# A change to a kernel

A Trainium2 kernel in raw Bass. Each change is traced through the code before it is run; then its result is given, and at the end why.

## The inputs

From the reference program:

~~~python
D_MODEL = 1024
BATCH = 1
SEQ = 512
DEPTH = 1
N_MIXERS = 2
HEAD_DIM = 64
MIX_WIDTH = 3 * D_MODEL // 4
MEM_WIDTH = D_MODEL - MIX_WIDTH
MEM_HEADS = 4
MEM_HEAD_DIM = MEM_WIDTH // MEM_HEADS
MEM_TOKENS = 256
RWKV_HEADS = MIX_WIDTH // HEAD_DIM
DECAY_LORA = 64
ICLR_LORA = 64
GATE_LORA = 128
RWKV_COLS = 3 * MIX_WIDTH + DECAY_LORA + ICLR_LORA + GATE_LORA
RWKV_IN = RWKV_COLS + MEM_WIDTH
DIFF_HEADS = MIX_WIDTH // (2 * HEAD_DIM)
DIFF_IN = 3 * MIX_WIDTH + MEM_WIDTH
D_FF = 4 * D_MODEL
N_RWKV_LAYERS = (DEPTH + N_MIXERS - 1) // N_MIXERS
N_DIFF_LAYERS = DEPTH // N_MIXERS
Q_BLOCK = 128
RMS_EPS = 1e-6
GN_EPS = 64e-5
DEPTH_2 = 2
FOX_HEADS = 8
NSA_HEADS = 8
NSA_KV_GROUPS = 2
NSA_GROUP_SIZE = NSA_HEADS // NSA_KV_GROUPS
CMP_BLOCK = 32
CMP_STRIDE = 16
SLC_BLOCK = 64
N_SELECT = 16
WINDOW = 512
POOL_WINDOWS = (2, 4, 8, 16)
POOL_GROUP = D_MODEL // len(POOL_WINDOWS)
FFN_HIDDEN = -(-8 * D_MODEL // (3 * 256)) * 256
NEG_INF = -1e30
BIG = 1e30
def setup_inputs(seed=0):
    out = dict(first_inputs(seed))
    for name, value in second_inputs(seed + 1).items():
        if name != "x":
            out[name + "_2"] = value
    return out
def setup_inputs(seed=0):
    import zlib
    import numpy as np
    out = dict(_drawn_inputs(seed))
    spreads = {}
    factors = {'mem_norm_g': 8.0,
     'mem_q_norm_g': 8.0,
     'mem_k_norm_g': 8.0,
     'rw_w2': 16.469,
     'rw_a0': 12.544,
     'rw_lnx_b': 44.094,
     'norm_ffn_g': 3.296,
     'rw_k_k': 37.716,
     'rw_k_a': 8.0,
     'rw_lnx_g': 8.0,
     'nsa_cmp_pe_2': 17.749,
     'norm_g_2': 4.953,
     'fox_b_f_2': 4.501,
     'pool_scale_2': 7.909}
    for name, (base, spread) in spreads.items():
        noise = np.random.default_rng([zlib.crc32(name.encode()), seed]).standard_normal(out[name].shape)
        drawn = base * np.exp(spread * noise) if base else spread * noise
        out[name] = jnp.asarray(drawn.astype(out[name].dtype))
    for name, factor in factors.items():
        out[name] = (out[name] * factor).astype(out[name].dtype)
    return out
~~~

## The kernel

This version passes the check below. Parts that the changes do not touch are left out, as marked.

~~~python
from collections import namedtuple
from contextlib import ExitStack
from itertools import product as pairs_of
import concourse.bass as bass
from concourse import mybir
F32 = mybir.dt.float32
F32R = mybir.dt.float32r
ALU = mybir.AluOpType
ACT = mybir.ActivationFunctionType
AX = mybir.AxisListType
P = 128
T = 512
D = 1024
KT = D // P
TT = T // P
M = 256
HD = 64
MIX = 768
PAIRS = MIX // P
LOG_DECAY = 0.6065306597126334
CH = 64
NCH = T // CH
# ... lines 23 to 38 left out
    at, out = 0, {}
# ... lines 40 to 46 left out
class Kernel:
# ... lines 48 to 65 left out
        self.ps = ctx.enter_context(nc.psum_tensor("psum", [P, 8, BANK], F32))
# ... lines 67 to 87 left out
        def columns(w, c0=0):
# ... lines 89 to 128 left out
    def load_panels(self, sp, until):
        until = min(until, self.n_panels)
        start = 0
        for name, n, view, kind in self.phases:
            lo, hi = max(self.loaded, start), min(until, start + n)
# ... lines 134 to 212 left out
    for at in range(done, n):
# ... lines 214 to 218 left out
        self.sem, self.n, self.at = f.sem(name), len(steps), {s: i for i, s in enumerate(steps)}
# ... lines 220 to 227 left out
    def wait(self, eng, name, rnd, back=0):
        eng.wait_ge(self.sem, self.n * rnd + (self.n * (1 - back) + self.at[name] + 1))
SLAB_R, SLAB_K, SLAB_V, SLAB_WA, SLAB_G, SLAB_Q = 0, 6, 12, 18, 19, 20
LEVELS = range(1, 6)
MASK_LEVEL0_T, MASK_BEFORE_T, MASK_UPTO_T = 6, 7, 8
PREP_ACT = ["k_squared", "v_still", "kk_log", "kk_root", "e_pos", "e_neg", "e_prev", "pass"]
PREP_DVE = ["cum", "k_part", "k_new", "kk_clip", "kk", "rk", "ah", "bonus", "rh_kept"]
PREP_POOL = ["mid", "mid_prev", "ends", "passes", "b", "bh", "kh", "rh"]
# ... lines 236 to 247 stand in the diff
        dve += [f"t1_{lv - 1}", f"m0_{lv}"] + ([f"t0_{lv}"] if lv < 5 else []) + [f"m1_{lv}"]
    dve += ["g", "q"]
    pool = ["below1_0", "below1_1", "inv_eye0", "inv_eye1"] + [f"below{lv}_{e}" for lv in range(2, 6) for e in both]
    return act, dve, pool, pe
FRONT = (("rw", 10), ("rw", 9), ("mem", 0), ("mem", 1)) + tuple(("rw", 3 * n + i) for i in range(3) for n in range(3))
class Front:
    def __init__(self, k, f, slab, both, mix, mixed_at):
        self.k, self.f, self.slab, self.both, self.mix = k, f, slab, both, mix
# ... lines 256 to 262 left out
        self.sums = f.sb("square_sums", [P, TT + 2])
# ... lines 264 to 283 left out
        at, size = self.next_place, 4
# ... lines 285 to 292 left out
    for table, tile, row, out in ((VEC_A, t.vec_a, ROW_A, out_a), (VEC_B, t.vec_b, ROW_B, out_b)):
# ... lines 294 to 308 left out
def front(k, t, block, scan):
    nc, ps, ins, f, slab = k.nc, k.ps, k.ins, t.f, t.slab
# ... lines 311 to 385 left out
        for lv in range(6):
# ... lines 387 to 532 left out
    def _(dve):
# ... lines 534 to 567 left out
        for s, (kind, b) in enumerate(groups):
# ... lines 569 to 609 left out
            if s == 18:
                dve.wait_ge(lora_done, 2 * PAIRS)
                scan.decay_sum(dve, 0)
            if s == 19:
                scan.new_key(dve, 0)
            if s == 20:
                scan.clip(dve, 0)
            if s == 21:
                scan.unit_key(dve, 0)
            if s == 22:
                scan.against(dve, 0)
            if s == 24:
                scan.bonus(dve, 0)
    @block.tensor
    def _(pe):
        scan.begin_pe(pe)
        pe.wait_ge(cut, 1)
        pe.wait_ge(gain_landed, 16)
# ... lines 628 to 665 left out
        for s, (kind, b) in enumerate(groups):
# ... lines 667 to 749 left out
                    last = pe.matmul(ps[rows, 3, :], k.v_mem[:, i, h * HD:(h + 1) * HD], t.probs_T[:, i, :], start=i == 0, stop=i == 1)
                last.then_inc(mixed, 1)
            if s == 20:
                pe.wait_ge(copied, heads)
                scan.key_norm(pe, 0)
            if s == 23:
                scan.bonus_sum(pe, 0)
        pe.wait_ge(placed, heads)
Scan = namedtuple("Scan", "square still root decays clip decay_sum new_key unit_key against bonus middles scaled_keys reader key_norm bonus_sum begin_act begin_dve begin_pool begin_pe main act_s dve_p pe_s state temps")
def scan_chunks(k, t, passes, mix):
    nc, ps, f, slab, lw, rate = k.nc, k.ps, t.f, t.slab, t.lw, t.rate
    cols = {n: k.col_a[:, ROW_A[n]:ROW_A[n] + PAIRS] for n in ("rw_k_k", "rw_k_a", "rw_r_k")}
    sq, rn, kk, kn, cum, mid, v_st, e_pos = (mix[:, i, :] for i in range(8))
    prev = slab[:, SLAB_WA, :]
    rk_sum, kh = sq, kn
    bh, ar, ends = t.bh, t.ar, t.ends
    ah, rh = ar[:, 0, :], ar[:, 1, :]
    def two(name, shape):
        return [t.place(f"{name}{e}", [P, *shape]) for e in range(2)]
    inv_T, rb = (two(s, [TT, CH]) for s in ("inv_T", "rb"))
    t.next_place = t.overlay
    tok = t.place("tok", [P, TT, 4, P])
    at_ab = t.next_place
    ab, inv, x = (two(s, [TT, CH]) for s in ("ab", "inv", "x"))
    at_state = at_ab + 4 * 4 * T
    at_temps = at_state + 4 * (NCH - 1) * PAIRS * HD
    temps = [nc.alloc_sbuf_tensor_at(f"close_{s}", [P, 2, T], F32, offset=at_temps + 4 * 2 * T * n) for n, s in enumerate(("rstd", "squares"))]
    state = nc.alloc_sbuf_tensor_at("close_state", [P, NCH - 1, PAIRS, HD], F32, offset=at_state)
    below, aks = two("below", [5, TT, CH]), two("aks", [TT, 2, CH])
    a_av, w_u = t.place("a_av", [P, 2, TT, P]), two("w_u", [TT, P])
    bank_x, bank_m, bank_t = ((e, e + 3) for e in range(3))
    act_s, dve_s, pool_s, pe_s = (Steps(f, n, s) for n, s in zip(
        ("act_done", "vector_done", "pool_done", "tensor_done"), main_steps()))
    act_p, dve_p, pool_p, pe_p = (Steps(f, n, s) for n, s in zip(
# ... lines 784 to 791 left out
    def on_tiles(mask):
        return mask.unsqueeze(1).broadcast_to([P, TT, CH])
# ... lines 794 to 805 left out
    def square(act, p):
        pe_p.wait(act, "rk_sum", p, 1)
        act_p.did("k_squared", act.activation(sq, blk(slab, SLAB_K + p), ACT.Square, scale=col(cols["rw_k_k"], p)))
    def still(act, p):
        pe_s.wait(act, "turn3", p, 1)
        dve_p.wait(act, "bonus", p, 1)
        act_p.did("v_still", act.copy(v_st[:], blk(slab, SLAB_V + p)))
    def root(act, p):
        dve_p.wait(act, "kk_clip", p)
        act_p.did("kk_log", act.activation(rn, rn, ACT.Ln, scale=KK_SCALE))
        act_p.wait(act, "kk_log", p)
        act_p.did("kk_root", act.activation(rn, rn, ACT.Exp, scale=-0.5, bias=k.eps[:, 2:3]))
    def decays(act, p):
        pool_p.wait(act, "mid", p)
        dve_p.wait(act, "rh_kept", p, 1)
        act_p.did("e_pos", act.activation(e_pos, mid, ACT.Exp, scale=-LOG_DECAY))
        pool_p.wait(act, "mid_prev", p)
        act_p.wait(act, "e_pos", p)
        act_p.did("e_neg", act.activation(mid, mid, ACT.Exp, scale=LOG_DECAY))
        act_p.did("e_prev", act.activation(prev, prev, ACT.Exp, scale=-LOG_DECAY))
        pool_p.wait(act, "passes", p)
        act_p.did("pass", act.activation(blk(passes, p), ends[:], ACT.Exp, scale=-LOG_DECAY))
    def clip(dve, p):
        pe_p.wait(dve, "kk_sum", p)
        dve_p.wait(dve, "kk", p, 1)
        dve_p.did("kk_clip", dve.tensor_scalar(rn, ps[:, 7, :], 1e-24, None, ALU.max))
    def decay_sum(dve, p):
        pool_p.wait(dve, "passes", p, 1)
        dve_p.did("cum", dve.tensor_tensor_scan(cum, k.restart[:], blk(lw, p), 0.0, ALU.mult, ALU.add))
    def new_key(dve, p):
        pe_s.wait(dve, "turn3", p, 1)
        pool_p.wait(dve, "kh", p, 1)
        dve_p.wait(dve, "rk", p, 1)
        dve_p.did("k_part", dve.scalar_tensor_tensor(kn, blk(rate, p), 1.0, blk(slab, SLAB_K + p), ALU.subtract, ALU.mult))
        dve_p.wait(dve, "k_part", p)
        dve_p.did("k_new", dve.scalar_tensor_tensor(kn, kn, col(cols["rw_k_a"], p), blk(slab, SLAB_K + p), ALU.mult, ALU.add))
    def unit_key(dve, p):
        act_p.wait(dve, "kk_root", p)
        pool_p.wait(dve, "b", p, 1)
        dve_p.wait(dve, "ah", p, 1)
        dve_p.did("kk", dve.scalar_tensor_tensor(kk, blk(slab, SLAB_K + p), col(cols["rw_k_k"], p), rn, ALU.mult, ALU.mult))
        pe_p.wait(dve, "kk_sum", p)
        dve_p.wait(dve, "k_new", p)
        dve_p.did("rk", dve.scalar_tensor_tensor(rk_sum[:], blk(slab, SLAB_R + p), col(cols["rw_r_k"], p), kn, ALU.mult, ALU.mult))
    def against(dve, p):
        act_p.wait(dve, "e_prev", p)
        dve_p.wait(dve, "kk", p)
        pe_s.wait(dve, "turn3", p, 1)
        dve_p.did("ah", dve.scalar_tensor_tensor(ah, kk, -1.0, prev, ALU.mult, ALU.mult))
    def bonus(dve, p):
        pe_p.wait(dve, "rk_sum", p)
        act_p.wait(dve, "v_still", p)
        dve_p.did("bonus", dve.tensor_tensor(blk(slab, SLAB_V + p), ps[:, 7, :], v_st[:], ALU.mult))
        pool_p.wait(dve, "rh", p)
        dve_p.wait(dve, "rk", p)
        dve_p.did("rh_kept", dve.tensor_tensor(blk(slab, SLAB_R + p), blk(slab, SLAB_R + p), e_pos, ALU.mult))
    def middles(pool, p):
        dve_p.wait(pool, "cum", p)
        pool_p.wait(pool, "bh", p, 1)
        pool_p.wait(pool, "kh", p, 1)
        pool_p.did("mid", pool.tensor_tensor(per_chunk(mid), per_chunk(cum), mids.broadcast_to([P, NCH, CH]), ALU.subtract))
        pool_p.wait(pool, "mid", p)
        dve_p.wait(pool, "ah", p, 1)
        pool_p.did("mid_prev", pool.tensor_tensor(prev, mid, blk(lw, p), ALU.subtract))
        act_p.wait(pool, "pass", p, 1)
        pool_p.did("ends", pool.tensor_tensor(ends[:].unsqueeze(2), per_chunk(cum)[:, 0:NCH - 1, CH - 1:CH], mids[:, 0:NCH - 1], ALU.subtract))
        pool_p.wait(pool, "ends", p)
        pool_p.did("passes", pool.tensor_tensor(ends[:].unsqueeze(2), ends[:].unsqueeze(2), mids[:, 1:NCH], ALU.add))
    def scaled_keys(pool, p):
        dve_p.wait(pool, "kk", p)
        pe_s.wait(pool, "turn3", p, 1)
        pool_p.did("b", pool.tensor_tensor(bh[:], kk, blk(rate, p), ALU.mult))
        act_p.wait(pool, "e_neg", p)
        pool_p.wait(pool, "b", p)
        pool_p.did("bh", pool.tensor_tensor(bh[:], bh[:], mid, ALU.mult))
        dve_p.wait(pool, "rk", p)
        pool_p.did("kh", pool.tensor_tensor(kh[:], kn, mid, ALU.mult))
    def reader(pool, p):
        act_p.wait(pool, "e_pos", p)
        pool_p.did("rh", pool.tensor_tensor(rh, blk(slab, SLAB_R + p), e_pos, ALU.mult))
    def key_norm(pe, p):
        act_p.wait(pe, "k_squared", p)
        dve_p.wait(pe, "bonus", p, 1)
        pe_p.did("kk_sum", pe.matmul(ps[:, 7, :], k.head_ones[:], sq, start=True, stop=True))
    def bonus_sum(pe, p):
        dve_p.wait(pe, "kk_clip", p)
        dve_p.wait(pe, "rk", p)
        pe_p.did("rk_sum", pe.matmul(ps[:, 7, :], k.head_ones[:], rk_sum[:], start=True, stop=True))
    def begin_act(act):
        act_s.begin(act)
        act_p.begin(act)
    def begin_dve(dve):
        dve_s.begin(dve)
        dve_p.begin(dve)
    def begin_pool(pool):
        pool_s.begin(pool)
        pool_p.begin(pool)
    def begin_pe(pe):
        pe_s.begin(pe)
        pe_p.begin(pe)
    def main(block, close):
        @block.scalar
        def _(act):
            def main(p, prep_next):
                def keep_tok(q):
                    pe_s.wait(act, f"turn{q}", p)
                    act_s.did(f"tok{q}", act.copy(tok[:, q, :, :], ps[:, 6 + q % 2, :].rearrange("p (n t) -> p n t", n=4)))
                def keep_x(e, lv):
                    pe_s.wait(act, f"x{e}_{lv}", p)
# ... lines 915 to 925 stand in the diff
                keep_tok(2)
                keep_tok(3)
                keep_x(0, 2)
                keep_x(1, 2)
                act_s.wait(act, "tok3", p)
                act_s.did("a_side", act.copy(a_av[:, :, :, 0:HD], tok[:, :, 0, :].rearrange("p q (e c) -> p e q c", e=2)))
                if prep_next:
                    still(act, p + 1)
                else:
                    close.keep_memory(act)
                keep_x(0, 3)
                pe_s.wait(act, "av", p)
                act_s.did("av", act.copy(a_av[:, :, :, HD:P], ps[:, 6, :].rearrange("p (e q v) -> p e q v", e=2, q=TT)))
                keep_x(1, 3)
                keep_x(0, 4)
                if prep_next:
                    root(act, p + 1)
                keep_x(1, 4)
                keep_x(0, 5)
                keep_x(1, 5)
                if prep_next:
                    decays(act, p + 1)
                for e in range(2):
                    pe_s.wait(act, f"wu{e}", p)
                    act_s.did(f"wu{e}", act.copy(w_u[e][:], ps[:, bank_t[e], :].rearrange("p (q c) -> p q c", q=TT)))
                pe_s.wait(act, "out", p)
                act_s.did("h", act.copy(by_parity(blk(rate, p)), out_halves(*OUT_H)))
                act_s.did("y", act.copy(by_parity(blk(slab, SLAB_K + p)), out_halves(*OUT_Y)))
            with act.Fori(0, PAIRS - 1) as p:
                main(p, True)
            main(PAIRS - 1, False)
            close.act(act)
        @block.vector
        def _(dve):
            def main(p, prep_next):
                def add_m(e, lv):
                    pe_s.wait(dve, f"m{e}_{lv}", p)
                    dve_s.wait(dve, f"m{e}_{lv - 1}" if lv > 1 else f"inv_T_eye{e}", p)
                    dve_s.did(f"m{e}_{lv}", dve.tensor_tensor(inv_T[e][:], low(bank_m[e]), inv_T[e][:], ALU.add))
                def add_t(e, lv):
                    pe_s.wait(dve, f"t{e}_{lv}", p)
                    dve_s.did(f"t{e}_{lv}", dve.tensor_tensor(inv[e][:], low(bank_t[e]), inv[e][:], ALU.add))
                for e in range(2):
                    pe_s.wait(dve, "b", p)
# ... lines 970 to 973 left out
                for e in range(2):
                    dve_s.did(f"rb{e}", dve.tensor_tensor(rb[e][:], twos(bank_t[e])[:, :, 1, :], mask(MASK_UPTO_T), ALU.mult))
                for e in range(2):
                    act_s.wait(dve, f"ab{e}", p)
                    dve_s.did(f"inv{e}", dve.tensor_tensor(inv[e][:], ab[e][:], mask(0), ALU.mult))
                for e in range(2):
                    pe_s.wait(dve, "k", p)
                    dve_s.did(f"aks{e}", dve.tensor_tensor(aks[e][:], twos(bank_m[e]), k.tri[:, MASK_BEFORE_T:MASK_UPTO_T + 1, :].unsqueeze(1)
                                                           .broadcast_to([P, TT, 2, CH]), ALU.mult))
                if prep_next:
                    decay_sum(dve, p + 1)
# ... lines 985 to 987 left out
                for lv in range(2, 6):
# ... lines 989 to 993 left out
                    if prep_next and lv == 2:
                        new_key(dve, p + 1)
                    if prep_next and lv == 3:
                        clip(dve, p + 1)
                    if prep_next and lv == 4:
                        unit_key(dve, p + 1)
                    if not prep_next and lv == 3:
                        k.split_low(dve, 0, 0, len(FRONT) + 1)
                if prep_next:
                    against(dve, p + 1)
                    bonus(dve, p + 1)
                pe_s.wait(dve, "out", p)
                eye = k.eye64[:].unsqueeze(1).unsqueeze(1).broadcast_to([P, 2, TT, HD])
                dve_s.did("g", dve.tensor_tensor(by_parity(blk(lw, p)), out_halves(*OUT_G), eye, ALU.add))
                dve_p.wait(dve, "rh_kept", p)
                kept = by_parity(blk(slab, SLAB_R + p))
                dve_s.did("q", dve.tensor_tensor(kept, out_halves(*OUT_Q), kept, ALU.add))
                if not prep_next:
# ... lines 1012 to 1014 left out
            with dve.Fori(0, PAIRS - 1) as p:
                main(p, True)
            main(PAIRS - 1, False)
            close.dve(dve)
        @block.gpsimd
        def _(pool):
            def main(p, prep_next, fold_last=True):
                def cut(e, lv):
                    act_s.wait(pool, f"ab{e}", p)
                    pool_s.did(f"below{lv}_{e}", pool.tensor_tensor(below[e][:, lv - 1], ab[e][:], mask(lv), ALU.mult))
# ... lines 1025 to 1029 left out
                for lv in range(2, 6):
                    for e in range(2):
                        cut(e, lv)
                    if prep_next and lv == 3:
                        middles(pool, p + 1)
# ... lines 1035 to 1038 left out
                if prep_next:
                    scaled_keys(pool, p + 1)
# ... lines 1041 to 1048 left out
        def _(pe):
            def mm(out, lhsT, rhs, start=True, stop=True):
                return pe.matmul(out, lhsT, rhs, start=start, stop=stop)
            halves = [slice(c * CH, (c + 1) * CH) for c in range(2)]
            def chunk(q, c):
                return slice(q * P + c * CH, q * P + (c + 1) * CH)
            def main(p, prep_next):
                def turn(q):
                    for n, src in enumerate((ah, bh, kh, v_st)):
                        last = pe.transpose(ps[:, 6 + q % 2, n * P:(n + 1) * P], src[:, q * P:(q + 1) * P], k.ident[:])
                    pe_s.did(f"turn{q}", last)
                def make_x(e, lv):
# ... lines 1061 to 1065 left out
                    for q in range(TT):
                        for cs in halves:
                            last = mm(ps[cs, bank_x[e], q * CH:(q + 1) * CH], below[e][cs, lv - 1, q, :], inv_T[e][cs, q, :])
                    pe_s.did(f"x{e}_{lv}", last)
                def make_m(e, lv):
                    act_s.wait(pe, f"x{e}_{lv}", p)
                    if lv == 1:
                        pool_s.wait(pe, f"inv_eye{e}", p)
                        dve_s.wait(pe, f"aks{e}", p)
                    else:
                        dve_s.wait(pe, f"t{e}_{lv - 1}", p)
                    for q in range(TT):
                        for cs in halves:
                            last = mm(ps[cs, bank_m[e], q * CH:(q + 1) * CH], inv[e][cs, q, :], x[e][cs, q, :])
                    pe_s.did(f"m{e}_{lv}", last)
                def make_t(e, lv):
                    for q in range(TT):
                        for cs in halves:
# ... lines 1084 to 1089 stand in the diff
                pool_p.wait(pe, "rh", p)
                act_s.wait(pe, "wu1", p, 1)
                for q in range(TT):
                    for e, rows, c, cs in quads:
                        last = mm(ps[cs, bank_t[e], q * P:(q + 1) * P], bh[rows, chunk(q, c)], ar[rows, :, chunk(q, c)])
# ... lines 1095 to 1111 stand in the diff
                    for e, rows, c, cs in quads:
                        last = mm(ps[cs, bank_m[e], q * P:(q + 1) * P], kh[rows, chunk(q, c)], ar[rows, :, chunk(q, c)])
                pe_s.did("k", last)
                act_s.wait(pe, "ab1", p)
                make_x(0, 1)
                make_x(1, 1)
                act_s.wait(pe, "tok0", p)
                turn(2)
                act_s.wait(pe, "tok1", p)
                turn(3)
                dve_s.wait(pe, "rb1", p)
                make_m(0, 1)
                make_t(0, 1)
                make_m(1, 1)
                for lv in range(2, 6):
                    make_x(0, lv)
                    make_t(1, lv - 1)
                    make_x(1, lv)
# ... lines 1130 to 1135 stand in the diff
                        for e in range(2):
                            for q in range(TT):
                                at = (e * TT + q) * HD
                                for cs in halves:
                                    last = mm(ps[cs, 6, at:at + HD], aks[e][cs, q, 0, :], tok[cs, q, 3, halves[e]])
                        pe_s.did("av", last)
                        if prep_next:
                            key_norm(pe, p + 1)
                if prep_next:
                    bonus_sum(pe, p + 1)
                for e in range(2):
                    act_s.wait(pe, "av", p)
                    dve_s.wait(pe, f"m{e}_5", p)
                    for q in range(TT):
# ... lines 1150 to 1155 stand in the diff
                for q in range(TT):
                    lo, hi = slice(q * CH, (q + 1) * CH), slice((TT + q) * CH, (TT + q + 1) * CH)
# ... lines 1158 to 1172 stand in the diff
            close.pe(pe)
        @block.sync
        def _(sp):
            close.load(sp)
    return Scan(square, still, root, decays, clip, decay_sum, new_key, unit_key, against, bonus, middles, scaled_keys, reader, key_norm, bonus_sum,
                begin_act, begin_dve, begin_pool, begin_pe, main, act_s, dve_p, pe_s, state, temps)
class Close:
    order = (4, 5, 0, 1, 2, 3)
    def __init__(self, k, f, slab, lw, rate, passes, out, state, temps, ar, scan, mix):
        self.k, self.slab, self.lw, self.rate, self.passes, self.out, self.scan, self.mix = k, slab, lw, rate, passes, out, scan, mix
        self.state = state
        self.rstd, self.squares = temps
        flat = ar.rearrange("p a t -> p (a t)")
        self.g2, self.mean_of, self.centre_of = flat[:, 0:MIX], flat[:, MIX:MIX + P], flat[:, MIX + P:MIX + 2 * P]
# ... lines 1187 to 1192 left out
    def fold(self, eng, p):
        def block(tile, b):
            return tile[:, b, :] if isinstance(b, int) else tile[:, bass.ds(b, 1), :].rearrange("p a t -> p (a t)")
        for tile, b, n in ((self.lw, p, NCH - 2), (self.slab, SLAB_R + p, NCH - 1)):
            here = block(tile, b)[:, CH:(n + 1) * CH].rearrange("p (c t) -> p c t", t=CH)
            yield eng.tensor_tensor(here, here, block(self.passes, p)[:, 0:n].unsqueeze(2).broadcast_to([P, n, CH]), ALU.mult)
    def load(self, sp):
        self.scan.pe_s.wait(sp, "turn3", PAIRS - 1)
        sp.dma_start(self.g2, self.k.ins["rw_g2"][0]).then_inc(self.landed, 16)
        self.k.load_panels(sp, self.k.first_panel["w_out"] + 4)
    def tables(self, pool):
        self.scan.pe_s.wait(pool, "turn3", PAIRS - 1)
# ... lines 1205 to 1217 left out
    def keep_memory(self, act):
        self.scan.dve_p.wait(act, "rh_kept", PAIRS - 1)
        act.copy(self.out[:, PAIRS:KT, :], self.slab[:, SLAB_Q:SLAB_Q + 2, :])
        self.k.split_high(act, 0, 0, len(FRONT) + 1)
    def pe(self, pe):
        ps, slab, lw, state = self.k.ps, self.slab, self.lw, self.state
# ... lines 1224 to 1242 left out
        self.scan.act_s.wait(pe, "av", PAIRS - 1)
        for i in range(2):
            self.gate(pe, i)
        self.scan.act_s.wait(pe, "y", PAIRS - 1)
# ... lines 1247 to 1306 left out
    def root(self, act, p):
# ... lines 1308 to 1314 left out
    def dve(self, dve):
        ps, slab, rate, state = self.k.ps, self.slab, self.rate, self.state
        def chunk(n):
            return rate[:, 0:PAIRS, n * CH:(n + 1) * CH]
        def add(i):
# ... lines 1320 to 1322 left out
            dve.tensor_tensor(y, ps[:, 2 + p, CH:T], y, ALU.add).then_inc(self.added, 1)
# ... lines 1324 to 1335 left out
        self.scan.act_s.wait(dve, "y", PAIRS - 1)
# ... lines 1337 to 1363 left out
class MixOperand:
# ... lines 1365 to 1368 left out
        self.hi, self.lo = (k.nc.alloc_sbuf_tensor_at(f"mix_{name}", [P, KT, T], F32R, offset=at + size * n) for n, name in enumerate(("high", "low")))
        self.high, self.low = f.sem("mix_high"), f.sem("mix_low")
    def high_of(self, act, b):
        act.copy(self.hi[:, b, :], self.mix[:, b, :]).then_inc(self.high, 1)
    def low_of(self, dve, b):
        dve.wait_ge(self.high, self.order.index(b) + 1)
        dve.tensor_tensor(self.lo[:, b, :], self.mix[:, b, :], self.hi[:, b, :], ALU.subtract).then_inc(self.low, 1)
    def halves(self, b, at=slice(None)):
# ... lines 1377 to 1379 left out
def rwkv_block(k, mix, mixed_at, mix_parts):
    with Phase(k, "rwkv") as g:
        slab, both = g.sb("slab", [P, 22, T]), g.sb("lw_rate", [P, 2 * PAIRS, T])
        passes = g.sb("passes", [P, PAIRS, NCH - 1])
        lw, rate = both[:, 0:PAIRS, :], both[:, PAIRS:2 * PAIRS, :]
        with Phase(k, "front") as f:
            t = Front(k, f, slab, both, mix, mixed_at)
            scan = scan_chunks(k, t, passes, mix)
# ... lines 1388 to 1445 left out
    def __init__(self, k, t, g0, kinds, sums, name="stream", bank_set=lambda pos: 3 * (pos % 2)):
        self.k, self.t, self.g0, self.kinds, self.sums, self.bank_set = k, t, g0, kinds, sums, bank_set
# ... lines 1448 to 1545 left out
        per = self.kinds[pos][1] // self.counts[pos]
        at = (self.base + 2 * self.first[pos] + 2 * (i // per)) % 8 * 2 * PW + i % per * PW + m * P
        return [w[:, at:at + P] for w in self.flat]
    def bank(self, pos, n, width=HALF):
# ... lines 1550 to 1636 left out
class Turner:
    def __init__(self, t, name, tiles, aside, fine=()):
        self.tiles, self.aside = tiles, aside
# ... lines 1640 to 1650 left out
    def turn(self, pool, q, first_ready, b22_ready, b21_ready):
        r = self.tile(q)
        pool.wait_ge(*first_ready)
        pool.tensor_tensor(r[:, 4], r[:, 0], r[:, 1], ALU.subtract).then_inc(self.turned, 1)
        pool.wait_ge(*b22_ready)
        pool.wait_ge(self.turned, 4 * q + 1)
        pool.tensor_tensor(r[:, 5], r[:, 3], r[:, 4], ALU.subtract).then_inc(self.turned, 1)
        pool.tensor_tensor(r[:, 6], r[:, 3], r[:, 0], ALU.subtract).then_inc(self.turned, 1)
        pool.wait_ge(*b21_ready)
        pool.wait_ge(self.turned, 4 * q + 2)
        pool.tensor_tensor(r[:, 7], r[:, 2], r[:, 5], ALU.subtract).then_inc(self.turned, 1)
    def split_high(self, act, q, n, to, *ready):
        lo, hi = self.groups(q)[n]
        for wait in ready:
            act.wait_ge(*wait)
        if hi > 4:
            act.wait_ge(self.turned, 4 * q + hi - 4)
        if lo == 0:
            act.copy(self.aside[:, 0, q, :], self.tile(q)[:, 0, :])
            lo = 1
        act.copy(to[:, lo - 1:hi - 1, :], self.tile(q)[:, lo:hi, :]).then_inc(self.high, 1)
    def split_low(self, dve, q, n, to, to_high):
        lo, hi = self.groups(q)[n]
        dve.wait_ge(self.high, self.first(q) + n + 1)
        if lo == 0:
            dve.tensor_tensor(self.aside[:, 1, q, :], self.tile(q)[:, 0, :], self.aside[:, 0, q, :], ALU.subtract)
            lo = 1
# ... lines 1678 to 1691 left out
        self.quads, at = place("quads", [P, 2, 4, HALF], F32, mix_at)
        self.part, at = place("part", [P, T], F32, at)
        self.sums, at = place("sums", [P, 3, 4, P], F32, at)
        if at > attention_from:
            raise ValueError(f"the feed-forward layer's tiles end at {at}, the mixes' at {attention_from}")
        x, at = [], attention_from
# ... lines 1698 to 1703 left out
        odd_hi, at = place("hidden_high_odd", [P, KT, T], F32R, at)
        odd_lo, at = place("hidden_low_odd", [P, KT, T], F32R, at)
# ... lines 1706 to 1708 left out
        even_lo, at = place("hidden_low_even", [P, KT, T], F32R, at_lo)
# ... lines 1710 to 1714 left out
        self.op_hi, at = place("operand_high", [P, KT, T], F32R, attention_to)
        self.op_lo, at = place("operand_low", [P, KT, T], F32R, at)
        self.by_token, at = place("rstd_by_token", [P, TT], F32, at)
        self.total, at = place("square_total", [P, T], F32, -(-at // 32) * 32)
# ... lines 1719 to 1723 left out
        self.t, self.two, self.total = t, squares, total
# ... lines 1725 to 1746 left out
    def halves(self, b, at=slice(None)):
# ... lines 1748 to 1758 left out
        self.k, self.t, self.mix, self.sums, self.gain, self.stream, self.turner = k, t, mix, sums, gain, stream, turner
# ... lines 1760 to 1786 left out
        k, sums, stream, turner = self.k, self.sums, self.stream, self.turner
# ... lines 1788 to 1818 left out
        k, sums, stream, turner = self.k, self.sums, self.stream, self.turner
# ... lines 1820 to 1867 left out
        self.k, self.t, self.sums, self.first, self.stream, self.turner, self.next_x = k, t, sums, first, stream, turner, next_x
        self.bent, self.bent_second, self.high, self.low, self.made, self.freed, self.added = t.sems(
            "ffn", "bent", "bent_second", "high", "low", "made", "freed", "added")
        self.last = len(FFN) - 1
        self.after = stream.g0 + len(FFN)
# ... lines 1873 to 1878 left out
        at = 2 * (p % CHUNK)
# ... lines 1880 to 1933 left out
        two = self.quad(pos)[:, 0:2]
# ... lines 1935 to 1958 left out
        k, stream, sums = self.k, self.stream, self.sums
# ... lines 1960 to 2007 left out
        two = self.quad(pos)[:, 2:4]
# ... lines 2009 to 2035 left out
        k, stream, sums = self.k, self.stream, self.sums
# ... lines 2037 to 2102 left out
def attn_project(k, t, block, a, x, mid_done, ahead):
    ps, ins, g0, heads, f = k.ps, k.ins, k.first_panel["attn_in"], t.mix, t.f
# ... lines 2105 to 2110 left out
    sums = k.ones[0:FOX_H, 0:1].broadcast_to([FOX_H, T])
# ... lines 2112 to 2126 left out
    def parts_of(s):
        n, m = groups[s]
        name = ATTN_IN[n]
        if name == "doubles":
            hi, lo = ((a.ks_hi, a.ks_lo), (a.kw_hi, a.kw_lo))[m]
# ... lines 2132 to 2163 left out
        for rows in halves:
# ... lines 2165 to 2191 left out
        def columns(bank, w, m, width, first=False):
# ... lines 2193 to 2337 left out
    def _(dve):
# ... lines 2339 to 2343 left out
        for s, (n, m) in enumerate(groups):
# ... lines 2345 to 2368 left out
            if s in parted:
# ... lines 2370 to 2372 left out
                for rows, hi, to in parts_of(s)[1]:
                    dve.tensor_tensor(to, raw_of(s)[rows], hi, ALU.subtract).then_inc(low, 1)
# ... lines 2375 to 2397 left out
class Compressed:
# ... lines 2399 to 2419 left out
    def turn(self, pe, g):
        pe.wait_ge(self.copied, g + 1)
        for t in range(TT):
            at = slice(t * P, (t + 1) * P)
            last = pe.transpose(self.bank(g)[:, at], self.z(g)[:, at], self.k.ident[:])
        last.then_inc(self.turned, 1)
# ... lines 2426 to 2469 left out
        rows, g = slice(32 * (h % self.heads), 32 * (h % self.heads) + 32), h // self.heads
        return self.a.vc[rows, g, :], self.room[rows, 6 + g, :]
class AttentionOut:
# ... lines 2473 to 2475 left out
        self.hi, self.lo = (k.nc.alloc_sbuf_tensor_at(f"heads_{name}", [P, KT, T], F32R, offset=at + size * n) for n, name in enumerate(("high", "low")))
        self.high, self.low = f.sem("heads_high"), f.sem("heads_low")
    def high_of(self, act, b):
        act.copy(self.hi[:, b, :], self.heads[:, b, :]).then_inc(self.high, 1)
    def low_of(self, dve, b):
        dve.wait_ge(self.high, b + 1)
        dve.tensor_tensor(self.lo[:, b, :], self.heads[:, b, :], self.hi[:, b, :], ALU.subtract).then_inc(self.low, 1)
    def halves(self, b, at=slice(None)):
# ... lines 2484 to 2486 left out
class TokenSteps:
# ... lines 2488 to 2494 left out
        self.tiles = ((3, 2, 0, 1), (1, 3, 2, 0))
# ... lines 2496 to 2513 left out
        at = u % self.slots
# ... lines 2515 to 2528 left out
    def scores(self, pe, s, which=range(5)):
        a, (kind, i) = self.a, self.steps[s]
        g = i // 2
        for bank in which:
            if s:
                pe.wait_ge(self.lowered, 2 * TT * (s - 1) + self.bank_read[bank])
            for e, t in self.score_banks[bank]:
                q = (a.fq if kind == "fox" else a.nq)[:, 2 * i + e, t * P:(t + 1) * P]
                n, (at, c) = (t + 1) * P, self.s_at[e][t]
                hi, lo = {"fox": (a.fk_hi[:, 2 * i + e, 0:n], a.fk_lo[e][:, i, 0:n]), "slc": (a.ks_hi[:, g, 0:n], a.ks_lo[:, g, 0:n]),
# ... lines 2539 to 2547 left out
        a, s, e, at = self.a, u // 2, u % 2, u % self.slots
# ... lines 2549 to 2563 left out
        at = u % self.slots
# ... lines 2565 to 2575 left out
        s, at = u // 2, u % self.slots
# ... lines 2577 to 2591 left out
        at, c = u % self.slots, self.z_at[TT - 1]
# ... lines 2593 to 2595 left out
        at = u % self.slots
# ... lines 2597 to 2601 left out
    def turn(self, pe, s, i):
        n = self.n_pieces * s + i
        for u in sorted({2 * s + e for e, _, _ in self.piece_parts[i]}):
            pe.wait_ge(self.scaled, u + 1)
            pe.wait_ge(self.scaled_a, u + 1)
            pe.wait_ge(self.scaled_v, u + 1)
        if n >= 2:
            pe.wait_ge(*self.copied(n - 2))
        for e, j, c in self.piece_parts[i]:
            for t in range(j, TT):
                at = self.z_at[t] + j * P
                last = pe.transpose(self.k.ps[:, self.turn_bank + n % 2, c + (t - j) * P:c + (t - j + 1) * P],
                                    self.z(2 * s + e)[:, at:at + P], self.k.ident[:])
        last.then_inc(self.turned, 1)
    def copy_piece(self, eng, s, i):
        n = self.n_pieces * s + i
        bank, to = self.k.ps[:, self.turn_bank + n % 2, :], self.w_T[:, s % 2]
# ... lines 2619 to 2800 left out
        self.quads, _ = place("quads", [P, 3, 4, HALF], F32)
        self.sums, at_sums = place("sums", [P, 3, 4, P], F32)
# ... lines 2803 to 2816 left out
        self.before, _ = place("band_before", [P, 4, 16], F32, at_sums + 4 * 8 * P)
# ... lines 2818 to 2829 left out
class Project:
    def __init__(self, k, t, name, kts, x, gain, after):
        self.k, self.t, self.name, self.x, self.gain, self.after = k, t, name, x, gain, after
        self.chunks, at = [], 0
# ... lines 2834 to 2855 left out
        k, ps, n, x = self.k, self.k.ps, self.n, self.x
# ... lines 2857 to 2884 left out
        for h, at in enumerate(PARTS):
# ... lines 2886 to 2899 left out
        at, t = PARTS[h], self.t
# ... lines 2901 to 2929 left out
        at, k, t = PARTS[h], self.k, self.t
# ... lines 2931 to 2938 left out
    def root(self, act, h):
        at, k, t = PARTS[h], self.k, self.t
# ... lines 2941 to 2966 left out
        at, t = PARTS[h], self.t
# ... lines 2968 to 2996 left out
    def __init__(self, k, t, name, before, gain=None):
        self.k, self.t, self.before, self.gain = k, t, before, gain
# ... lines 2999 to 3002 left out
        at, t = PARTS[h], self.t
        if j == 0:
            dve.wait_ge(self.before.rooted, h + 1)
        two = t.mixed[:, 2 * j:2 * j + 2, at]
        dve.tensor_tensor(two, two, t.post[:, at].unsqueeze(1).broadcast_to([P, 2, at.stop - at.start]), ALU.mult).then_inc(self.parted, 1)
    def add_of(self, dve, h, j):
        at, x = PARTS[h], self.k.xT
        dve.wait_ge(self.parted, KT // 2 * h + j + 1)
        two = x[:, 2 * j:2 * j + 2, at]
# ... lines 3012 to 3015 left out
        at, t = PARTS[h], self.t
# ... lines 3017 to 3020 left out
        at, t = PARTS[h], self.t
# ... lines 3022 to 3059 left out
class Differences:
# ... lines 3061 to 3070 left out
    def turn(self, pool, q):
        r = self.t.pair_tiles[q % 2]
        pool.wait_ge(self.gained, 2 * q + 2)
        pool.tensor_tensor(r[:, 4], r[:, 1], r[:, 0], ALU.subtract).then_inc(self.turned, 1)
        pool.wait_ge(self.turned, 4 * q + 1)
        pool.tensor_tensor(r[:, 5], r[:, 3], r[:, 4], ALU.subtract).then_inc(self.turned, 1)
        pool.tensor_tensor(r[:, 6], r[:, 3], r[:, 1], ALU.subtract).then_inc(self.turned, 1)
        pool.wait_ge(self.turned, 4 * q + 2)
        pool.tensor_tensor(r[:, 7], r[:, 2], r[:, 5], ALU.subtract).then_inc(self.turned, 1)
# ... lines 3080 to 3087 left out
class Gated:
# ... lines 3089 to 3091 left out
        self.name, self.g0, self.last = name, k.first_panel[name], len(GATED) - 1
# ... lines 3093 to 3110 left out
        at = 2 * (p % (2 * DOWN_CHUNK))
# ... lines 3112 to 3116 left out
    def end_bank(self, o, h, m):
        turn = o if o < 2 else 2 + 2 * h + o - 2
# ... lines 3119 to 3127 left out
        for h, at in enumerate(PARTS):
# ... lines 3129 to 3183 left out
        at = 2 * DOWN_CHUNK * (c % 2) + i
# ... lines 3185 to 3245 left out
        at = self.before_end()
        self.t.owners = [[(self.gathered, at + 8)], [(self.gathered, at + 10)], [(self.gathered, at + 12)]]
    def count(self, pe, h):
        at, t = PARTS[h], self.t
# ... lines 3250 to 3365 left out
        at = PARTS[h] if h is not None else slice(0, T)
# ... lines 3367 to 3374 left out
    def root(self, act, h):
# ... lines 3376 to 3408 left out
    def scale_or_join(self, dve, pos):
# ... lines 3410 to 3416 left out
        else:
            dve.wait_ge(self.bent, p + 1)
            dve.tensor_tensor(gate, gate, self.t.quads[:, 2], ALU.mult).then_inc(self.joined, 1)
# ... lines 3420 to 3561 left out
class PoolMixer:
# ... lines 3563 to 3637 left out
    def root(self, act, h):
# ... lines 3639 to 3654 left out
    def channels(self, pe, h):
# ... lines 3656 to 3659 left out
        for g in range(4):
            self.x.wait_taken(pe, h, 2 * g)
            for n, slot in enumerate(slots):
                tok = slice((2 * h + n) * P, (2 * h + n + 1) * P)
# ... lines 3664 to 3753 left out
    def emit(self, block):
# ... lines 3755 to 3762 left out
        def _(act):
            def square(h, b):
# ... lines 3765 to 3904 left out
~~~

## The check

Each version is built for the chip and then run in the instruction-level simulator with its race detector on. The run must end, and the outputs must be finite and agree with the reference within bounds. A version can fail by a data race, a semaphore race, a deadlock, NaN or inf, wrong values, a read of memory that it has not written, or a refusal by the build. The simulator fills memory that was never written with NaN and refuses most reads of bytes that still belong to an earlier tile.

## Change 1, to the kernel above

~~~diff
--- before.py
+++ after.py
@@ -236,12 +236,12 @@
 PREP_PE = ["kk_sum", "rk_sum"]
 def main_steps():
     both = range(2)
-    pe = ["b", "turn0", "turn1", "ab", "k", "x0_1", "x1_1", "turn2", "turn3", "m0_1", "t0_1", "m1_1"]
+    pe = ["b", "ab", "turn0", "turn1", "k", "x0_1", "x1_1", "turn2", "turn3", "m0_1", "t0_1", "m1_1"]
     for lv in range(2, 6):
         pe += [f"x0_{lv}", f"t1_{lv - 1}", f"x1_{lv}", f"m0_{lv}"] + ([f"t0_{lv}"] if lv < 5 else []) + [f"m1_{lv}"]
         pe += ["av"] if lv == 2 else []
     pe += ["wu0", "wu1", "out"]
-    act = ["tok0", "ab0", "ab1", "tok1", "x0_1", "x1_1", "tok2", "tok3", "x0_2", "x1_2", "a_side", "x0_3", "av", "x1_3", "x0_4", "x1_4",
+    act = ["ab0", "ab1", "tok0", "tok1", "x0_1", "x1_1", "tok2", "tok3", "x0_2", "x1_2", "a_side", "x0_3", "av", "x1_3", "x0_4", "x1_4",
            "x0_5", "x1_5", "wu0", "wu1", "h", "y"]
     dve = [f"{n}{e}" for n in ("inv_T", "inv_T_eye", "rb", "inv", "aks") for e in both] + ["m0_1", "t0_1", "m1_1"]
     for lv in range(2, 6):
@@ -915,11 +915,11 @@
                     act_s.did(f"x{e}_{lv}", act.copy(x[e][:], low(bank_x[e])))
                 if prep_next:
                     square(act, p + 1)
-                keep_tok(0)
                 for e in range(2):
                     pe_s.wait(act, "ab", p)
                     pool_s.wait(act, f"below5_{e}", p, 1)
                     act_s.did(f"ab{e}", act.copy(ab[e][:], low(bank_x[e])))
+                keep_tok(0)
                 keep_tok(1)
                 keep_x(0, 1)
                 keep_x(1, 1)
@@ -1084,6 +1084,14 @@
                             last = mm(ps[cs, bank_t[e], q * CH:(q + 1) * CH], x[e][cs, q, :], inv[e][cs, q, :])
                     pe_s.did(f"t{e}_{lv}", last)
                 quads = [(e, halves[e], c, halves[c]) for e in range(2) for c in range(2)]
+                def new_states():
+                    for q in range(TT):
+                        for e, rows, c, cs in quads:
+                            mm(ps[rows, 3 + c, (TT + q) * CH:(TT + q + 1) * CH], tok[cs, q, 2, rows], tok[cs, q, 3, rows], stop=False)
+                def read_values():
+                    for q in range(TT):
+                        for e, rows, c, cs in quads:
+                            mm(ps[rows, 3 + c, q * CH:(q + 1) * CH], tok[cs, q, 3, rows], aks[e][cs, q, 1, :], stop=False)
                 if p == 0:
                     t.banks_free(pe, 2)
                 dve_p.wait(pe, "ah", p)
@@ -1095,17 +1103,17 @@
                 pe_s.did("b", last)
                 if p == 0:
                     t.banks_free(pe, 1)
-                act_p.wait(pe, "v_still", p)
-                dve_p.wait(pe, "bonus", p)
-                act_s.wait(pe, "av", p, 1)
-                turn(0)
-                turn(1)
                 act_s.wait(pe, "y", p, 1)
                 dve_s.wait(pe, "q", p, 1)
                 for q in range(TT):
                     for e, rows, c, cs in quads:
                         last = mm(ps[cs, bank_x[e], q * CH:(q + 1) * CH], ah[rows, chunk(q, c)], bh[rows, chunk(q, c)])
                 pe_s.did("ab", last)
+                act_p.wait(pe, "v_still", p)
+                dve_p.wait(pe, "bonus", p)
+                act_s.wait(pe, "av", p, 1)
+                turn(0)
+                turn(1)
                 if p == 0:
                     t.banks_free(pe, 0)
                 for q in range(TT):
@@ -1130,6 +1138,8 @@
                     make_m(0, lv)
                     if lv < 5:
                         make_t(0, lv)
+                    if lv == 4:
+                        new_states()
                     make_m(1, lv)
                     if lv == 2:
                         act_s.wait(pe, "tok3", p)
@@ -1150,6 +1160,7 @@
                         for cs in halves:
                             last = mm(ps[cs, bank_t[e], q * P:(q + 1) * P], inv_T[e][cs, q, :], a_av[cs, e, q, :])
                     pe_s.did(f"wu{e}", last)
+                read_values()
                 act_s.wait(pe, "wu0", p)
                 act_s.wait(pe, "wu1", p)
                 w, u = slice(0, HD), slice(HD, P)
@@ -1158,15 +1169,11 @@
                     for e, rows, c, cs in quads:
                         mm(ps[rows, c, lo], w_u[e][cs, q, w], rb[e][cs, q, :])
                     for e, rows, c, cs in quads:
-                        mm(ps[rows, 3 + c, lo], w_u[e][cs, q, u], rb[e][cs, q, :], stop=False)
-                    for e, rows, c, cs in quads:
-                        mm(ps[rows, 3 + c, lo], tok[cs, q, 3, rows], aks[e][cs, q, 1, :], start=False)
+                        mm(ps[rows, 3 + c, lo], w_u[e][cs, q, u], rb[e][cs, q, :], start=False)
                     for e, rows, c, cs in quads:
                         mm(ps[rows, c, hi], w_u[e][cs, q, w], tok[cs, q, 1, rows])
                     for e, rows, c, cs in quads:
-                        mm(ps[rows, 3 + c, hi], tok[cs, q, 1, rows], w_u[e][cs, q, u], stop=False)
-                    for e, rows, c, cs in quads:
-                        last = mm(ps[rows, 3 + c, hi], tok[cs, q, 2, rows], tok[cs, q, 3, rows], start=False)
+                        last = mm(ps[rows, 3 + c, hi], tok[cs, q, 1, rows], w_u[e][cs, q, u], start=False)
                 pe_s.did("out", last)
             for p in range(PAIRS):
                 main(p, p + 1 < PAIRS)
~~~

### Trace

1. The hunks, in order.
 - `main_steps`: the PE list moves "ab" ahead of "turn0"; the ACT list moves "ab0", "ab1" ahead of "tok0".
 - ACT body: `keep_tok(0)` moves after the two `ab` copies (banks 0 and 3 read, then bank 6).
 - PE body: defines `new_states` (banks 3 and 4, columns 256 to 511) and `read_values` (banks 3 and 4, columns 0 to 255), both with `stop=False` and default `start=True`.
 - PE body: the "ab" matmuls (banks 0 and 3) move ahead of `turn(0)`, `turn(1)` (banks 6 and 7).
 - Level loop: `new_states()` goes between `make_t(0, 4)` and `make_m(1, 4)`.
 - After the wu matmuls: `read_values()`.
 - Output loop: the two paired products in banks 3 and 4 lose their in-loop opening matmul; the remaining one has `start=False`.

2. Do the step lists match the issue order? PE now issues b, ab, turn0, turn1, k; the list reads the same. ACT issues ab0, ab1, tok0, tok1; the list reads the same. A wait names its step through `self.at[name]`, so the counts move with the lists. PE waits for ab1 before `make_x(0, 1)`, for tok0 before `turn(2)`, for tok1 before `turn(3)`. No name is dropped, and the totals per round stay equal.

3. Can the reordered start deadlock? "ab" needs the previous round's y and q. Both follow the previous "out", which PE has already issued. The turns need `v_still`, `bonus` of this round and the previous av. None of these awaits this round's "ab": `still` and `bonus` for p+1 are issued in round p, and their "turn3" waits carry back 1. At p = 0 they come from the front. ACT's ab0 awaits the PE "ab" and the previous `below5`. No cycle appears.

4. Are the operands of the early "ab" ready? It reads `ah` and `bh`. PE waited `dve_p` "ah" and `pool_p` "rh" before "b", and the "b" matmuls already read `bh` and `ar`. `banks_free(pe, 0)` stood after "ab" in the old order too, and `banks_free(pe, 1)` stays ahead of it. This closes on those lines.

5. The bank numbers: `((e, e + 3) for e in range(3))` gives bank_x = (0, 3), bank_m = (1, 4), bank_t = (2, 5). So `3 + c` in the new functions is bank 3 for c = 0, which is head 1's x bank, and bank 4 for c = 1, which is head 1's m bank. Columns of `new_states`: q = 0 gives 256 to 319, q = 3 gives 448 to 511. The x and m products use q*64, thus 0 to 255. Bytes are disjoint, banks are shared. Each quad covers 64 rows, and e = 0, 1 together cover all four quadrants.

6. Are the inputs of `new_states` written? It reads `tok[..., 2, ...]` and `tok[..., 3, ...]` for every q. PE waited for act "tok3" at level 2, and ACT's tok0, tok1, tok2 precede it. The tok data is ready at level 4. `aks` for `read_values` was waited before `make_m(0, 1)` and `make_m(1, 1)`. Inputs close.

7. Does anyone read bank 3 while `new_states` writes it? PE order at lv = 4: make_x(0,4), make_t(1,3), make_x(1,4), make_m(0,4), make_t(0,4), new_states, make_m(1,4). make_x(1,4) puts its product into bank 3, and ACT's `keep_x(1, 4)` copies `low(bank_x[1])` out after "x1_4". PE's waits between make_x(1,4) and `new_states` are those of `make_m(0, 4)`: act "x0_4" and dve "t0_3". `make_t(0, 4)` has no wait. The wait for act "x1_4" is inside `make_m(1, 4)`, issued after `new_states`.

8. Does ACT's order cover it? ACT does keep_x(0,4), then `root(act, p + 1)` when there is a next pair (two activations over 512 columns), then keep_x(1,4). The released count is x0_4; x1_4 comes later. In round 0 PE needs only 8 + 8 small matmuls of 64 columns before `new_states`, while ACT has the root still to do, so the copy out of bank 3 may well start inside or beside the 16 new matmuls. In round 5 there is no root, and keep_x(1,4) follows keep_x(0,4) directly; still nothing orders it. The dve "t0_3" wait concerns bank 2 and says nothing of x1_4. So a TensorE write and a ScalarE read of bank 3, on all quadrants, are unordered. The Trainium skill's PSUM page makes this a collision even at disjoint columns, and asks for semaphores by bank × quadrant.

9. Is bank 4 in the same state? Its last reader is DVE's `add_m(1, 3)`. The opening lines of `make_x` are left out, but its right operand is `inv_T[e]`, which add_m writes, so make_x(1,4) would need m1_3. Not decided by printed waits, and not needed for the finding.

10. Do the early partial sums survive? By the same PSUM page, a matmul with `first_mm` clears the bits of the whole bank on its quadrants. After `new_states`, make_m(1,4) starts groups in bank 4, make_x(1,5) in bank 3, make_m(1,5) in bank 4, all with start=True. Then `read_values` starts 16 more. By then the bits of columns 256 to 511 are clear, the data kept.

11. Follow that to the output loop. For q = 0, `mm(ps[rows, 3 + c, hi], ..., start=False)` finds clear bits and overwrites, so the `tok` 2 × `tok` 3 product is lost from the state term. In the lo columns, read_values' q = 1, 2, 3 starts clear q = 0's bits, so at q = 0, 1, 2 the start=False product overwrites the read value; only q = 3 keeps its bit and accumulates. The old code completed each pair before the next start on that bank × quadrant. The loss occurs on every schedule and gives finite wrong values.

12. Are the banks free for `read_values`? make_m(1,5) waited act x1_5, and the wu stage waits dve m1_5. Bank 3 and bank 4 readers have ended. This place closes.

13. Ranking. Two faults stand: the unordered ACT read against PE write on bank 3 at level 4 of the first round, and the lost partial sums, certain but visible only in outputs compared at the end. The race detector meets the bank conflict first; if it goes only by bytes, the outcome would be wrong values instead. The forecast is a PSUM bank conflict.

Verdict before the run: it fails with a data race (chance of passing: 3 in 100).

### Result

The version failed with a data race.

~~~text
PsumBankConflict: PSUM bank conflict (core 0): PE WRITE(psum) and the earlier PE WRITE(psum) both use PSUM bank 3, partitions 64-95, and nothing orders them: the earlier instruction is PE instruction #1024 and engine PE is only synchronized with PE instructions through #1008. PSUM collision: two Tensor Engine matmuls from different row tiles (stationary operands at SBUF partitions 64 and 0, tiling mode 64x64) write the same PSUM bank quadrant (partitions 64-127 and 64-127) without ordering. The PE array runs different row tiles of one tiling mode concurrently; on trn2 this is NRT error 1004 (PSUM_COLLISION) at 4 or more fp32 columns per matmul and silently wrong sums at 1-2 columns.
Prior Instruction I-2927 :  PE Matmult out=[dt.float32@psum_set+263872:[[4096, 64], [1, 64]]] in=[dt.float32@scan_inv_T1_54_set+16576:[[256, 64], [1, 64]], dt.float32@scan_below1_68_set+82880:[[1280, 64], [1, 64]]] start_tensor_calc=True stop_tensor_calc=True tile_size=(64, 64) tile_position=(64, 64)  update:S[front_tensor_done]++1
Current Instruction I-2948 :  PE Matmult out=[dt.float32@psum_set+263936:[[4096, 64], [1, 64]]] in=[dt.float32@scan_tok_57_set+448:[[2048, 64], [1, 64]], dt.float32@scan_tok_57_set+320:[[2048, 64], [1, 64]]] start_tensor_calc=True stop_tensor_calc=False tile_size=(64, 64) tile_position=(0, 64) 
~~~

## Trying a fix

Steps 7, 10 and 11 hold, but the message pairs two PE writes. The earlier, #1024 (I-2927), is `make_x(1, 4)`'s last matmul: q = 3, row tile 64, bank 3. The current, I-2948, is `new_states` at q = 0, e = 1, c = 0: row tile 0, same partitions. Counting back, `make_x(1, 4)` and `make_t(1, 3)` have eight matmuls each, so #1008 ends `x0_4`, which `make_m(0, 4)` awaited. The inserted `new_states()` sets it off. A wait alone would not preserve its sums: `make_m(1, 4)` and level 5 start banks 3 and 4 again. Both helpers belong after level 5 and its waits, ahead of the `wu` waits. Each bank and head half then needs one opening start, at q = 0, with every later product using `start=False`.

~~~diff
--- before.py
+++ after.py
@@ -1088,9 +1088,9 @@
                     for q in range(TT):
                         for e, rows, c, cs in quads:
-                            mm(ps[rows, 3 + c, (TT + q) * CH:(TT + q + 1) * CH], tok[cs, q, 2, rows], tok[cs, q, 3, rows], stop=False)
+                            mm(ps[rows, 3 + c, (TT + q) * CH:(TT + q + 1) * CH], tok[cs, q, 2, rows], tok[cs, q, 3, rows], start=q == 0, stop=False)
                 def read_values():
                     for q in range(TT):
                         for e, rows, c, cs in quads:
-                            mm(ps[rows, 3 + c, q * CH:(q + 1) * CH], tok[cs, q, 3, rows], aks[e][cs, q, 1, :], stop=False)
+                            mm(ps[rows, 3 + c, q * CH:(q + 1) * CH], tok[cs, q, 3, rows], aks[e][cs, q, 1, :], start=False, stop=False)
                 if p == 0:
                     t.banks_free(pe, 2)
@@ -1139,6 +1139,4 @@
                     if lv < 5:
                         make_t(0, lv)
-                    if lv == 4:
-                        new_states()
                     make_m(1, lv)
                     if lv == 2:
@@ -1161,4 +1159,5 @@
                             last = mm(ps[cs, bank_t[e], q * P:(q + 1) * P], inv_T[e][cs, q, :], a_av[cs, e, q, :])
                     pe_s.did(f"wu{e}", last)
+                new_states()
                 read_values()
                 act_s.wait(pe, "wu0", p)
~~~

`make_m(1, 5)` awaits ACT's `x1_5`, and the `wu1` stage awaits DVE's `m1_5`, so the last writes and reads of banks 3 and 4 end first. Thereafter bank `3 + c` sees only row tile `c`. The q = 0 starts clear both column halves; other first products overwrite and final ones add. Step counts and allocations do not change. The remaining risks are a check against opening columns with `start=False` and a hidden fault in the earlier `ab`. Chance of passing: 87 in 100.

The patched version stopped with an error in the simulator.

~~~text
RuntimeError: I-3073: start=False matmul into psum outside an open accumulation group in that PSUM bank (none started, already stopped, or the data belongs to another group): missing start=True?
~~~

### A second try, on top of the first

The row-tile conflict is gone; the first patch fell short in group closing. I-3073 is a `start=False` matmul outside an open group. Counting from I-2948, every earlier opening in the two helpers ran if the left-out part of `make_x` issues two waits, and I-3073 is then likely the output loop's first `hi` product with `u`, at q = 0 and in bank 3. The `lo` product with `u` before it has the default `stop=True` and closes the group that now spans both column halves; I-3073 finds it "already stopped". Change 1 brought that default when it reduced each pair to one closing matmul; the first patch joined the groups and kept it. The repair tried here is to hold each joined group open and stop it only at its last product: the `hi` one at q = `TT - 1`.

~~~diff
--- before.py
+++ after.py
@@ -1169,9 +1169,9 @@
                         mm(ps[rows, c, lo], w_u[e][cs, q, w], rb[e][cs, q, :])
                     for e, rows, c, cs in quads:
-                        mm(ps[rows, 3 + c, lo], w_u[e][cs, q, u], rb[e][cs, q, :], start=False)
+                        mm(ps[rows, 3 + c, lo], w_u[e][cs, q, u], rb[e][cs, q, :], start=False, stop=False)
                     for e, rows, c, cs in quads:
                         mm(ps[rows, c, hi], w_u[e][cs, q, w], tok[cs, q, 1, rows])
                     for e, rows, c, cs in quads:
-                        last = mm(ps[rows, 3 + c, hi], tok[cs, q, 1, rows], w_u[e][cs, q, u], start=False)
+                        last = mm(ps[rows, 3 + c, hi], tok[cs, q, 1, rows], w_u[e][cs, q, u], start=False, stop=q == TT - 1)
                 pe_s.did("out", last)
             for p in range(PAIRS):
~~~

Each bank and head half now has one start, at q = 0 of `new_states`, and one stop, at the last `hi` product; everything between is in the open group. Banks 0 and 1 keep their separate groups. Order, step counts and waits are unchanged, and the results are read after `out`. The risk is that the stop of one head half closes the other half's group in the same bank, though the likely count says the `lo` products of both passed that way. Chance of passing: 85 in 100.

The patched version passed the check.

The pass confirms that both column halves can share one group, with one start and one stop per bank and head half. It does not identify I-3073: that count guessed at two waits in the left-out opening of `make_x`. The first patch cures the conflict and keeps the early `ab` and the products ahead of the `wu` waits. The second patch changes only stop flags, which have no effect on trn2, so it answers the simulator's group rule and leaves what a chip would do unchanged. It gives up `new_states` inside level 4. The patched version was not run on a chip.

## Why change 1 failed

The deciding rule, in the message and in the Trainium skill's PSUM page, is that different row tiles of one tiling mode may not write one bank × quadrant unordered. Before the change, the paired products in bank 3 followed `act_s.wait(pe, "wu1", p)`, which lies behind ACT's copy of `x1_5`; those in bank 4 were also behind DVE's `m1_5`.

The second run met a rule of the simulator: for these products a `start=False` matmul needs an open group in its bank, and a default stop closes that group although other columns still await products. By the PSUM page the stop flag changes nothing on trn2, so this refusal is about group marking. The loss of sums in steps 10 and 11 is a separate matter: there a new start clears the bits of the whole bank on its quadrants. The first patch had already removed the later starts.

Whether the reported pair really overlaps on a chip is unclear, with 18 matmuls between. Change 1 would harm a chip anyway by its lost partial sums, by the PSUM page; this was not run.

The trace in hindsight. The forecast of a bank conflict was right, but the message names a neighbouring pair. Steps 7 and 8 decided it: they found the missing "x1_4" wait before `new_states`, yet blamed ACT's read of bank 3. No step compared PE's own row tiles. The ACT pair is also unordered by the printed lines; no run shows it.

Step 3 is false in one detail. Of the two, `still` alone waits for "turn3" with back 1; `bonus` waits for "rk_sum", which PE issues in round p through `bonus_sum(pe, p + 1)`. Its finding of no deadlock does not change.

Step 1 is false where it says that the pairs in banks 3 and 4 lose their in-loop opening matmul. The old opening products with `u` stay in the loop, now with `start=False`; the second product of each pair is the one that moves out. Steps 11 and 13 also expect finite wrong values from the lost sums in the simulator. The second run refused a `start=False` matmul for its group, and change 1 has the same default stops in the output loop, so that fallback is unsupported: a refusal is the likelier outcome there.

Step 9 left bank 4 open because it rests on the left-out opening of `make_x`; the runs do not settle it, and the patched version no longer depends on it. The lost sums of steps 10 and 11 hold by the PSUM page, though no run isolated them. The patched version avoids them with a single start per bank and head half, after level 5. The first try handled those starts but missed the stops, which the second try set.

To carry over. When matmuls that use row tiles are moved early into a shared PSUM bank, compare the stationary start rows and output quadrants with PE's own earlier writes there and find the wait between them, besides checking other engines' reads and later starts in that bank. When groups are joined, keep one start, which decides the sums on a chip, and move the stop to the last product, which the simulator's group rule asked for with the products as written here.
